# A change to a kernel

A Trainium2 kernel in raw Bass. Each change is traced through the code before it is run; then its result is given, and at the end why.

## The inputs

From the reference program:

~~~python
D_MODEL = 1024
BATCH = 1
SEQ = 512
DEPTH = 1
CTX_LEN = 256
GRID_W = 64
HEAD_DIM = 128
N_HEADS_GDN = 4
N_HEADS_RET = 4
W_GDN = N_HEADS_GDN * HEAD_DIM
W_RET = N_HEADS_RET * HEAD_DIM
MIX_WIDTH = W_GDN + W_RET
IN_COLS = 4 * W_GDN + 4 * N_HEADS_GDN + 4 * W_RET
CONV_K = 5
CHUNK = 64
D_FF = ((8 * D_MODEL + 3 * 256 - 1) // (3 * 256)) * 256
ROPE_THETA = 10000.0
ROPE_SEQ_PAIRS = 16
ROPE_ROW_PAIRS = 24
ROPE_COL_PAIRS = 24
HALF = HEAD_DIM // 2
NORM_EPS = 1e-6
DEPTH_2 = 2
D_CONV = D_MODEL
CONV_GROUPS = 8
SHORT_CONV_K = 3
D_RNN = D_MODEL
RNN_HEADS = 4
RNN_HEAD_DIM = D_RNN // RNN_HEADS
RNN_CONV_K = 4
LRU_C = 8.0
N_BRANCH = 2
D_FF_2 = 2816
D_IN = 3 * D_CONV + 2 * D_RNN + N_BRANCH * D_MODEL
SPLITS = (D_CONV, 2 * D_CONV, 3 * D_CONV, 3 * D_CONV + D_RNN, 3 * D_CONV + 2 * D_RNN)
ALPHA = (2.0 * DEPTH_2) ** 0.25
BETA = (8.0 * DEPTH_2) ** -0.25
LN_EPS = 1e-5
_drawn_inputs = setup_inputs
def setup_inputs(seed=0):
    out = dict(first_inputs(seed))
    for name, value in second_inputs(seed + 1).items():
        if name != "x":
            out[name + "_2"] = value
    return out
def setup_inputs(seed=0):
    import zlib
    import numpy as np
    out = dict(_drawn_inputs(seed))
    spreads = {}
    factors = {'gdn_norm_g': 3.252,
     'ret_norm_g': 2.932,
     'b_merge_2': 4.31,
     'rc_b_2': 3.503,
     'rg_b_2': 6.706}
    for name, (base, spread) in spreads.items():
        noise = np.random.default_rng([zlib.crc32(name.encode()), seed]).standard_normal(out[name].shape)
        drawn = base * np.exp(spread * noise) if base else spread * noise
        out[name] = jnp.asarray(drawn.astype(out[name].dtype))
    for name, factor in factors.items():
        out[name] = (out[name] * factor).astype(out[name].dtype)
    return out
~~~

## The kernel

This version passes the check below. Parts that the changes do not touch are left out, as marked.

~~~python
from contextlib import ExitStack, contextmanager
import numpy as np
import concourse.bass as bass
from concourse import mybir
F32 = mybir.dt.float32
F32R = mybir.dt.float32r
U8 = mybir.dt.uint8
ALU = mybir.AluOpType
ACT = mybir.ActivationFunctionType
P = 128
D = 1024
KT = D // P
CTX, LAT = 256, 512
TOK = CTX + LAT
H = 4
NC = TOK // P
NCC = CTX // P
FF = 2816
FT = FF // P
# ... lines 20 to 25 left out
HSCALE = float(P) ** -0.5
TILES = 8
SLOTS, RAW = 4, 2
N_PROJ = 7 * H + 1 + H
N_B1 = N_PROJ + KT + 2 * FT + FT
N_LAYER = 2 * 3 * FT + 3 * KT + 5 * H + 4 * KT + KT
N_CHUNKS = N_B1 + LAYERS * N_LAYER
N_STREAM = N_CHUNKS + SLOTS
assert N_LAYER % SLOTS == 0
ADA_M = 6 * KT
# ... lines 36 to 40 left out
    return _o - n
C_COND, C_ADAB, C_GMIX, C_GFFN = _cols(2 * KT), _cols(ADA_M), _cols(KT), _cols(KT)
C_CONV, C_GDNG, C_RETG, C_FING = _cols(12 * 5), _cols(1), _cols(1), _cols(KT)
C_DTB, C_ALOG, C_RETL = _cols(8), _cols(8), _cols(8)
C_UP, C_DOWN = _cols(1), _cols(1)
C_LAY = _o
L_SC, L_RC, L_RCB, L_RGB, L_BM, L_LNG, L_LNB, L_AP, L_C8, L_N8 = 0, 24, 56, 64, 80, 96, 120, 144, 152, 160
# ... lines 48 to 57 stand in the diff
    @property
    def now(self):
        return self.base + self.k
@contextmanager
def rounds(engine, count, *pers):
    starts = [(t.base, t.k) for t, _ in pers]
    with engine.Fori(0, count) as i:
        for t, n in pers:
            t.base, t.k = i * n + (t.base + t.k), 0
        yield i
        for t, n in pers:
            assert t.k == n, (t.k, n)
    for (t, n), (base, k) in zip(pers, starts):
        t.base, t.k = base, k + count * n
def f32(ap):
    return ap.bitcast(F32)
def build(nc, x_in, stream, ada, params, consts, masks, rope, out, upto=99):
    ctx = ExitStack()
    with ctx:
        base = 16512
        KB = 1024
# ... lines 79 to 81 left out
        acts = at("acts", 0, [P, 34, 2, LAT], F32R)
# ... lines 83 to 104 left out
        XO = 136 * KB
        X = at("X", XO, [P, KT, LAT])
        big = [at(f"big{i}", XO + i * 3104, [P, 776]) for i in range(5)]
        WO = XO + 16 * KB
        w_hi = at("w_hi", WO, [P, SLOTS, TILES, P], F32R)
        w_lo = at("w_lo", WO + 16 * KB, [P, SLOTS, TILES, P], F32R)
        raw = at("raw", WO + 32 * KB, [P, RAW, TILES, P])
        MO = WO + 40 * KB
        ident = at("ident", MO, [P, P])
        ones = at("ones", MO + 512, [P, P])
# ... lines 115 to 123 left out
        epsc = at("epsc", so + 64 + 8 * ADA_M + 192, [P, 8])
        to = (so + 64 + 8 * ADA_M + 224 + 31) // 32 * 32
        tmp = [at(f"tmp{i}", to + i * 2 * KB, [P, LAT]) for i in range(4)]
# ... lines 127 to 133 left out
        ps = [ctx.enter_context(nc.psum_tensor(f"ps{i}", [P, 512], F32)) for i in range(8)]
        pair = lambda j: (acts[:, j, 0, :], acts[:, j, 1, :])
        def sem(name):
            return ctx.enter_context(nc.semaphore(name))
# ... lines 138 to 156 left out
        s_done = sem("done")
        s_dve = sem("dve")
# ... lines 159 to 175 left out
        s_hg = sem("hg")
        s_hh = sem("hh")
        s_hhi = sem("hhi")
        s_hi = sem("hi")
        s_hid = sem("hid")
# ... lines 181 to 190 left out
        s_lo = sem("lo")
        s_m2 = sem("m2")
        s_merge = sem("merge")
        s_mg = sem("mg")
        s_mh = sem("mh")
        s_mlo = sem("mlo")
        s_mod = sem("mod")
        s_msq = sem("msq")
        s_na = [sem(f"na{d}") for d in range(2)]
        s_nwT = [sem(f"nwT{d}") for d in range(2)]
        s_out = sem("out")
        s_pre = sem("pre")
        s_pread = sem("pread")
        s_prm = sem("prm")
        s_prod = sem("prod")
        s_qadd = sem("qadd")
# ... lines 207 to 220 left out
        s_rv = sem("rv")
        s_sig = sem("sig")
        s_sil = sem("sil")
        s_silu = sem("silu")
        s_spa = sem("spa")
        s_sq = sem("sq")
        s_sqadd = sem("sqadd")
        s_sqx = sem("sqx")
        s_ss = sem("ss")
        s_stat = sem("stat")
        s_std = sem("std")
        s_std0 = sem("std0")
        s_turn = sem("turn")
        s_turned = sem("turned")
        s_var = sem("var")
        s_vn = [sem(f"vn{d}") for d in range(2)]
        s_vp = [sem(f"vp{d}") for d in range(2)]
        s_wT = [sem(f"wT{d}") for d in range(2)]
        s_xc = sem("xc")
        s_xcf = sem("xcf")
        s_xch = sem("xch")
        s_xhi = sem("xhi")
        s_xin = sem("xin")
        s_xlo = sem("xlo")
        s_xn = sem("xn")
        s_xr = sem("xr")
        s_xres = sem("xres")
        s_y = sem("y")
        s_ya = sem("ya")
        s_yaf = sem("yaf")
        s_yah = sem("yah")
        s_yb = sem("yb")
# ... lines 253 to 255 left out
        items = [(kind, h) for kind in ("k", "v", "rk", "rq", "q", "z", "rg") for h in range(H)] + [("ab", 0)]
        WHOLE, CONV, NORMED, ROPED = ("k", "v", "rk", "ab"), ("k", "v", "q"), ("k", "q"), ("rk", "rq")
        count = lambda kinds: [sum(k in kinds for k, _ in items[:i + 1]) for i in range(len(items))]
        n_aux, n_c, n_conv = count(NORMED + ROPED), count(CONV + ROPED), count(CONV)
        n_last_rope = max(i for i, (k, _) in enumerate(items) if k in ROPED)
        pbuf = lambda j: big[j % 2]
# ... lines 262 to 268 stand in the diff
        def _(sp):
            sp.dma_start(prm[:, :], params).then_inc(s_prm, 16)
            sp.dma_start(xin[:, :, :], x_in).then_inc(s_xin, 16)
            def load_ada(g):
                if g >= ADA_GROUPS:
                    sp.wait_ge(s_ada_done, ADA_GROUP * (g - ADA_GROUPS + 1))
# ... lines 275 to 280 left out
            sp.dma_start(tmp[3][:, :], consts[:, 5 * P:9 * P]).then_inc(s_rm4, 16)
            sp.dma_start(ident[:, :], consts[:, 0:P]).then_inc(s_cst, 16)
            sp.dma_start(ones[:, :], consts[:, P:2 * P]).then_inc(s_cst, 16)
# ... lines 284 to 287 left out
            def load_chunk(n, slot):
                sp.dma_start(raw[:, slot, :, :].rearrange("p k n -> p (k n)"),
                             stream[bass.ds(n, 1), :, :].rearrange("a p n -> (a p) n")).then_inc(s_raw[slot], 16)
# ... lines 291 to 296 left out
            with rounds(sp, body, (split, RAW)) as i:
                for s in range(RAW):
                    sp.wait_ge(s_lo, split.up())
                    load_chunk(i * RAW + RAW + s, s)
            for n in range(RAW + body * RAW, N_STREAM):
                sp.wait_ge(s_lo, split.up())
                load_chunk(n, n % RAW)
        @block.gpsimd
        def _(pool):
            hi = Tally()
            def low_part(slot):
                pool.wait_ge(s_hi, hi.up())
                nc.gpsimd.tensor_tensor(w_lo[:, slot, :, :], raw[:, slot % RAW, :, :],
                                        f32(w_hi[:, slot, :, :]), ALU.subtract).then_inc(s_lo, 1)
# ... lines 311 to 316 left out
        def _(pe):
            mm = nc.tensor.matmul
            slot = [0]
            n_hi, n_lo = Tally(), Tally()
            def chunk(outs):
                s = slot[0] % SLOTS
                slot[0] += 1
                pe.wait_ge(s_hi, n_hi.up())
                for k in range(TILES):
                    for o, xh, xl, start, stop in outs(k):
                        mm(o, w_hi[:, s, k, :], xh, start=start, stop=False, skip_group_check=True)
                        mm(o, w_hi[:, s, k, :], xl, start=False, stop=False, skip_group_check=True)
                pe.wait_ge(s_lo, n_lo.up())
                for k in range(TILES):
                    for o, xh, xl, start, stop in outs(k):
                        last = mm(o, w_lo[:, s, k, :], xh, start=False, stop=stop, skip_group_check=True)
                last.then_inc(s_done, 1)
# ... lines 334 to 345 left out
            mm(ps[1][:, :], ones[:, :], big[2][:, CTX:TOK], start=True, stop=True).then_inc(s_ss, 1)
            pe.wait_ge(s_mod, 1)
            for i, (kind, h) in enumerate(items + [(None, 0)] * 2):
# ... lines 349 to 361 left out
                if i >= 2:
                    kind, h = items[i - 2]
                    j = i - 2
                    if kind in NORMED + ROPED:
# ... lines 366 to 369 left out
                        src = cbuf(j) if kind in NORMED else pbuf(j)
# ... lines 371 to 387 left out
            for q in range(H):
# ... lines 389 to 392 left out
                for t in range(NC):
                    for kk in range(2):
# ... lines 395 to 397 left out
                        xh, xl = (h1[:, k, a, t * P:(t + 1) * P] for a in range(2))
# ... lines 399 to 409 left out
            for j, (src, c) in enumerate(turned):
# ... lines 411 to 414 left out
                src = {"k": kT, "v": vfm, "rk": rkT}[src]
# ... lines 416 to 551 left out
            for j in range(2 * H):
                if j == 0:
                    pe.wait_ge(s_go[0], 4)
                    pe.wait_ge(s_go[1], 4)
                if j >= 2:
                    pe.wait_ge(s_hread, j - 1)
                pe.wait_ge(s_hsq, j + 1)
# ... lines 559 to 586 stand in the diff
                        acts[:, 8 + k, 1, :] if isinstance(k, int) else acts[:, bass.ds(k + 8, 1), 1, :]
                    pe.wait_ge(s_hid, n_hid.up())
                    pe.wait_ge(s_hi, n_hi.up())
                    for i, m in enumerate(seq):
                        if a and i == 4:
                            pe.wait_ge(s_prod, n_prod.now + 2)
# ... lines 593 to 631 stand in the diff
                    if h == 0:
                        pe.wait_ge(s_ya, n_mix["ya"].now)
                    if h:
                        pe.wait_ge(s_gelu, n_mix["gate"].up(2))
                    for j in range(4):
                        chunk(x_outs(ps[j]))
                    if h:
                        pe.wait_ge(s_sig, n_mix["half"].up())
                    pe.wait_ge(s_xc, n_mix["xc"].up(2))
                    def gates(t):
                        g, m, k = t // 4, (t // 2) % 2, t % 2
                        return [(ps[4 + 2 * g + m][:, :], *pair(32 + k), k == 0, k == 1)]
                    chunk(gates)
                n_mix["gate"].up(2)
                n_mix["half"].up(1)
                banks_read = (n_mix["gate"].now, n_mix["half"].now)
                ready = n_mix["yb"].up(KT)
                with rounds(pe, 4, (n_hi, 8), (n_lo, 8), (n_mix["merge"], 2)):
                    for j in range(2):
                        if j == 0:
                            pe.wait_ge(s_ya, n_mix["ya"].now)
                            pe.wait_ge(s_yb, ready)
                            pe.wait_ge(s_gelu, banks_read[0])
                            pe.wait_ge(s_sig, banks_read[1])
                        pe.wait_ge(s_merge, n_mix["merge"].up())
                        b = 4 * j
                        chunk(lambda k: [(ps[b][:, :], *pair(8 + k), k == 0, k == KT - 1)])
# ... lines 659 to 669 stand in the diff
            A = nc.scalar.activation
            step = Tally()
            def link(ins):
                ins.then_inc(s_act, 1)
                act.wait_ge(s_act, step.up())
            slot = [0]
            loaded, used = [Tally(), Tally()], Tally()
            def hi_part():
                s = slot[0] % SLOTS
                slot[0] += 1
                act.wait_ge(s_raw[s % RAW], loaded[s % RAW].up(16))
                A(w_hi[:, s, :, :], raw[:, s % RAW, :, :], ACT.Copy).then_inc(s_hi, 1)
            def done():
                act.wait_ge(s_done, used.up())
                hi_part()
            chunks = lambda n: ((used, n), (loaded[0], 8 * n), (loaded[1], 8 * n))
# ... lines 686 to 688 left out
            for k in range(KT):
                if k >= 2:
                    act.wait_ge(s_sqadd, k - 1)
                A(big[k % 2][:, 0:TOK], xin[:, k, :], ACT.Square).then_inc(s_sq, 1)
# ... lines 693 to 695 left out
            A(big[3][:, CTX:TOK], ps[1][:, :], ACT.Sqrt, scale=1.0 / D, bias=epsc[:, 0:1]).then_inc(s_std0, 1)
# ... lines 697 to 702 left out
            for i in range(n + 2):
                if i < n:
# ... lines 705 to 727 left out
                    elif kind in ROPED:
# ... lines 729 to 733 left out
                        act.sem_inc(s_pread, 1)
                        act.sem_inc(s_aux_in, 1)
# ... lines 736 to 743 left out
                if 0 <= j < n and items[j][0] in CONV:
                    kind, h = items[j]
                    act.wait_ge(s_cdone, n_c[j])
                    dst, c = {"k": kT, "q": qT, "v": vfm}[kind], cbuf(j)
# ... lines 748 to 799 left out
            A(tok[:, 6, :], ps[7][:, 192:240], ACT.Exp).then_inc(s_eG, 1)
# ... lines 801 to 813 left out
            for s in range(NC):
                both = [(d, order[d][s], 4 * d, gt[d]) for d in range(2)]
                for d, c, b, t in both:
                    act.wait_ge(s_dm[d], s + 1)
                    A(t[0][:, :, :], t[0][:, :, :], ACT.Exp).then_inc(s_e[d], 1)
                    if c >= NCC:
                        if s > NCC:
                            act.wait_ge(s_god[d], s - NCC)
                        A(t[6][:, :, :].rearrange("p h n -> p (h n)"), ps[b][:, :], ACT.Exp).then_inc(s_eg[d], 1)
# ... lines 823 to 838 left out
                for d, c, b, t in both:
                    act.wait_ge(s_wT[d], s + 1)
                    A(t[7][:, :, :].rearrange("p h n -> p (h n)"), ps[b][:, :], ACT.Copy,
                      scale=-1.0).then_inc(s_nwT[d], 1)
# ... lines 843 to 846 left out
            act.dma_start(X[:, :, :], x_in[:, :, CTX:TOK]).then_inc(s_xres, 16)
            for j in range(2 * H):
                src = (ogdn if j < H else oret)[:, j % H, :]
                if j >= 2:
                    act.wait_ge(s_hss, j - 1)
                A(tmp[j % 2][:, :], src, ACT.Square).then_inc(s_hsq, 1)
# ... lines 853 to 856 left out
                if j < H:
                    A(tmp[2][:, :], a[:, :], ACT.Sqrt, scale=1.0 / P, bias=epsc[:, 0:1]).then_inc(s_hstd, 1)
                else:
                    A(tmp[2][:, :], b[:, :], ACT.Square, scale=1.0 / P).then_inc(s_hm2, 1)
                    act.wait_ge(s_hvar, j - H + 1)
                    A(tmp[2][:, :], tmp[2][:, :], ACT.Sqrt, bias=epsc[:, 0:1]).then_inc(s_hstd, 1)
                act.wait_ge(s_yf, j + 1)
# ... lines 864 to 883 stand in the diff
                      ACT.Copy).then_inc(s_xhi, 1)
            def ffn():
                with rounds(act, FT // 2, *chunks(4), (prod, 2)) as i:
                    for j in range(2):
                        done()
                        A(tmp[0][:, :], ps[2 * j][:, :], ACT.Silu).then_inc(s_silu, 1)
                        done()
                        act.wait_ge(s_prod, 2 + prod.up())
                        A(acts[:, bass.ds(i * 2 + (8 + j), 1), 0, :], tmp[1][:, :], ACT.Copy).then_inc(s_hh, 1)
# ... lines 893 to 913 stand in the diff
                    A(mt[0][:, 0:LAT], ps[b][:, :], ACT.Copy).then_inc(s_cs, 1)
                    done()
                    done()
                    act.wait_ge(s_yaf, yaf.up())
                    A(acts[:, 8 + f, 0, :], mt[3][:, 0:LAT], ACT.Copy).then_inc(s_yah, 1)
                def rows(h, j):
                    done()
                    A(mt[j][:, 3:LAT + 3], ps[j][:, :], ACT.Copy).then_inc(s_xr, 1)
                def split_rows():
                    for j in range(2):
                        act.wait_ge(s_xcf, xcf.up())
                        A(acts[:, 32 + j, 0, :], mt[2 + j][:, 0:LAT], ACT.Copy).then_inc(s_xch, 1)
                def split_h(h):
                    for j in range(2):
                        act.wait_ge(s_hg, hg.up())
                        A(acts[:, 16 + 2 * h + j, 0, :], mt[4 + j][:, 0:LAT], ACT.Copy).then_inc(s_ybh, 1)
                def roots():
                    act.wait_ge(s_m2, m2.up())
                    for j in range(2):
                        A(mt[8 + j][:, 0:LAT], mt[8 + j][:, 0:LAT], ACT.Sqrt).then_inc(s_root, 1)
                for h in range(H):
# ... lines 935 to 939 left out
                    for j in range(2):
# ... lines 941 to 943 left out
                        if h:
                            act.wait_ge(s_yb, yb.up())
                        A(mt[4 + j][:, 0:LAT], ps[2 + j][:, :], ACT.Gelu_apprx_tanh).then_inc(s_gelu, 1)
                    done()
                    for j in range(2):
                        f = 2 * h + j
                        A(mt[6 + j][:, 0:LAT], ps[4 + j][:, :], ACT.Sigmoid, bias=lay[:, L_RGB + f:L_RGB + f + 1])
                        last = A(mt[8 + j][:, 0:LAT], ps[6 + j][:, :], ACT.Sigmoid,
                                 bias=lay[:, L_RGB + KT + f:L_RGB + KT + f + 1])
                    last.then_inc(s_sig, 1)
                    act.wait_ge(s_sig, sig.up())
                    for j in range(2):
                        f = 2 * h + j
                        A(mt[10 + j][:, 0:LAT], mt[8 + j][:, 0:LAT], ACT.Exp, scale=lay[:, L_C8 + f:L_C8 + f + 1])
                        A(mt[12 + j][:, 0:LAT], mt[8 + j][:, 0:LAT], ACT.Tanh,
                          scale=lay[:, L_N8 + f:L_N8 + f + 1]).then_inc(s_ath, 1)
                roots()
                split_h(H - 1)
                yb.up(2)
                with rounds(act, 4, *chunks(8), (merge, 2)) as i:
                    for j in range(2):
                        b, m = 4 * j, i * 2 + j
                        done()
                        done()
                        A(tmp[0][:, :], ps[b + 1][:, :], ACT.Sigmoid,
                          bias=lay[:, bass.ds(m + L_BM, 1)]).then_inc(s_mg, 1)
                        done()
                        done()
                        A(tmp[1][:, :], ps[b + 3][:, :], ACT.Sigmoid,
# ... lines 973 to 983 stand in the diff
        def _(dve):
            V = nc.vector
            TT, TS, STT, CP = V.tensor_tensor, V.tensor_scalar, V.scalar_tensor_tensor, V.tensor_copy
            step = Tally()
            def link(ins):
                ins.then_inc(s_dve, 1)
                dve.wait_ge(s_dve, step.up())
            flat = lambda t: t[:, :, :].rearrange("p h n -> p (h n)")
            for j, v in ((0, EPS), (1, P * EPS), (2, 0.0), (3, 0.0), (4, LN_EPS)):
                last = V.memset(epsc[:, j:j + 1], v)
# ... lines 994 to 999 stand in the diff
            for k in range(KT):
                dve.wait_ge(s_sq, k + 1)
                if k == 0:
                    CP(acc[:, 0:TOK], big[0][:, 0:TOK]).then_inc(s_sqadd, 1)
                else:
                    dve.wait_ge(s_sqadd, k)
                    TT(acc[:, 0:TOK], acc[:, 0:TOK], big[k % 2][:, 0:TOK], ALU.add).then_inc(s_sqadd, 1)
            dve.wait_ge(s_sqadd, KT)
            dve.sem_inc(s_acc, 1)
            dve.wait_ge(s_prm, 16)
            dve.wait_ge(s_ada_done, ADA_M)
            link(TT(mod[:, :, :], ps[0][:, 0:2 * ADA_M].rearrange("p (m v) -> p m v", v=2),
                    prm[:, C_ADAB:C_ADAB + ADA_M].unsqueeze(2).to_broadcast([P, ADA_M, 2]), ALU.add))
# ... lines 1013 to 1017 left out
            dve.sem_inc(s_mod, 1)
            for k in range(KT):
# ... lines 1020 to 1022 left out
                TS(b[:, CTX:TOK], xin[:, k, CTX:TOK], coef[:, 0, k:k + 1], mod[:, k, 0:1], ALU.mult,
                   ALU.add).then_inc(s_hval, 1)
                dve.wait_ge(s_hhi, k + 1)
                TT(h1[:, k, 1, :], b[:, 0:TOK], f32(h1[:, k, 0, :]), ALU.subtract).then_inc(s_h1, 1)
            n = len(items)
            for i in range(n + 2):
                if i < n and items[i][0] in CONV + ROPED:
# ... lines 1030 to 1046 left out
                    else:
                        if n_c[i] == 2 * H + 1:
                            dve.wait_ge(s_rope, 16)
                        dst, o, m = (rkT, 0, TOK) if kind == "rk" else (rqT, 2 * TOK, LAT)
                        TT(dst[:, h, :], b[:, 0:m], rope_sb[:, o:o + m], ALU.mult).then_inc(s_cdone, 1)
# ... lines 1052 to 1054 left out
                if j >= 0 and items[j][0] in NORMED:
                    kind, h = items[j]
                    dst, m = (kT, TOK) if kind == "k" else (qT, LAT)
                    dve.wait_ge(s_aux_read, n_aux[j])
                    link(V.reciprocal(big[4][:, 0:m], big[4][:, 0:m]))
                    TT(dst[:, h, :], dst[:, h, :], big[4][:, 0:m], ALU.mult).then_inc(s_fin, 1)
                if j >= 0 and items[j][0] in ROPED:
# ... lines 1062 to 1064 left out
                    if kind == "rk":
                        TT(c[:, 0:CTX], ps[5][:, 0:CTX], rope_sb[:, TOK:TOK + CTX], ALU.mult)
                        TT(c[:, CTX:TOK], ps[4][:, :], rope_sb[:, TOK + CTX:2 * TOK], ALU.mult).then_inc(s_aux_read, 1)
                        dst, m = rkT, TOK
                    else:
                        TT(c[:, 0:LAT], ps[4][:, :], rope_sb[:, 2 * TOK + LAT:], ALU.mult).then_inc(s_aux_read, 1)
                        dst, m = rqT, LAT
                    dve.wait_ge(s_aux_read, n_aux[j])
                    TT(dst[:, h, :], dst[:, h, :], c[:, 0:m], ALU.add).then_inc(s_fin, 1)
# ... lines 1074 to 1120 left out
            for j, (src, c) in enumerate(turned):
                dve.wait_ge(s_turn, j + 1)
                dst = {"k": ktok, "v": vtok, "rk": rktok}[src]
# ... lines 1124 to 1157 left out
            def merge(dst, d, rows, lev, src):
# ... lines 1159 to 1216 left out
            for j in range(2 * H):
                src = (ogdn if j < H else oret)[:, j % H, :]
# ... lines 1219 to 1221 left out
                if j >= H:
                    dve.wait_ge(s_hm2, j - H + 1)
                    STT(tmp[2][:, :], a[:, :], 1.0 / P, tmp[2][:, :], ALU.mult, ALU.subtract).then_inc(s_hvar, 1)
                    dve.wait_ge(s_hvar, j - H + 1)
                    link(STT(src, b[:, :], -1.0 / P, src, ALU.mult, ALU.add))
                dve.wait_ge(s_hstd, j + 1)
                link(V.reciprocal(tmp[2][:, :], tmp[2][:, :]))
                link(TT(src, src, tmp[2][:, :], ALU.mult))
                dve.sem_inc(s_hread, 1)
                STT(tmp[3][:, :], src, gn, z, ALU.mult, ALU.mult).then_inc(s_yf, 1)
                dve.wait_ge(s_yf, j + 1)
# ... lines 1233 to 1239 stand in the diff
                for i, k in enumerate([*seq, None]):
                    if k is not None:
                        ready(i)
                        residual(k).then_inc(s_pre, 1)
                        pre.up()
                    if i == 1:
                        dve.wait_ge(s_sqx, sqx.up())
                        CP(q, tmp[0][:, :]).then_inc(s_qadd, 1)
                        qadd.up()
                    elif i > 1:
                        dve.wait_ge(s_sqx, sqx.up())
                        dve.wait_ge(s_qadd, qadd.now)
# ... lines 1252 to 1280 stand in the diff
                if i < KT - 1:
                    dve.wait_ge(s_out, out_t.up())
                else:
                    dve.wait_ge(s_done, done.up())
            def hidden():
                with rounds(dve, FT // 2, (done, 4), (silu, 2), (prod, 2), (hh, 2), (hid, 2)) as i:
                    for j in range(2):
                        dve.wait_ge(s_hid, hid.now)
                        dve.wait_ge(s_silu, silu.up())
                        dve.wait_ge(s_done, done.up(2))
                        TT(tmp[1][:, :], tmp[0][:, :], ps[2 * j + 1][:, :], ALU.mult).then_inc(s_prod, 1)
                        dve.wait_ge(s_prod, 2 + prod.up())
                        dve.wait_ge(s_hh, hh.up())
                        TT(acts[:, bass.ds(i * 2 + (8 + j), 1), 1, :], tmp[1][:, :],
                           f32(acts[:, bass.ds(i * 2 + (8 + j), 1), 0, :]), ALU.subtract).then_inc(s_hid, 1)
                        hid.up()
                done.up(FT - 1)
            def modulated(part):
                return lambda k: STT(X[:, k, :], ps[k][:, :], mod[:, KT * part + k, 0:1], X[:, k, :],
# ... lines 1300 to 1313 stand in the diff
                       (gelu, KT), (yaf, KT), (xcf, KT), (m2, H), (hg, KT), (merged, KT), (ya, KT), (mlo, KT), (hid, 44),
                       (xlo, 24), (step, LAYER_STEPS)]
            def scaled_x():
                dve.wait_ge(s_xlo, xlo.now)
                for k in range(KT):
                    last = TS(X[:, k, :], X[:, k, :], ALPHA, None, ALU.mult)
                last.then_inc(s_dve, 1)
                step.up()
            def ln(j):
                c = lambda base: (lambda k: lay[:, base + KT * j + k:base + KT * j + k + 1])
                return dict(g=c(L_LNG), b=c(L_LNB))
            half = lambda k: STT(X[:, k, :], ps[k][:, :], 0.5, X[:, k, :], ALU.mult, ALU.add)
            whole = lambda k: TT(X[:, k, :], X[:, k, :], ps[k][:, :], ALU.add)
            with rounds(dve, LAYERS, *tallies) as l:
# ... lines 1328 to 1334 left out
                for f in range(KT):
                    b = 3 * (f % 2)
                    dve.wait_ge(s_cs, cs.up())
                    dve.wait_ge(s_done, done.up(2))
# ... lines 1339 to 1343 left out
                    dve.wait_ge(s_done, done.up())
                    dve.wait_ge(s_ya, ya.now)
                    TT(mt[3][:, 0:LAT], y, ps[b + 2][:, :], ALU.mult).then_inc(s_yaf, 1)
                    dve.wait_ge(s_yaf, yaf.up())
                    dve.wait_ge(s_yah, yah.up())
                    TT(acts[:, 8 + f, 1, :], mt[3][:, 0:LAT], f32(acts[:, 8 + f, 0, :]), ALU.subtract).then_inc(s_ya, 1)
# ... lines 1350 to 1353 left out
                for h in range(H + 1):
# ... lines 1355 to 1377 left out
                    if h < H:
                        dve.wait_ge(s_xcf, xcf.now)
                        for j in range(2):
                            dve.wait_ge(s_xch, xch.up())
                            TT(acts[:, 32 + j, 1, :], mt[2 + j][:, 0:LAT], f32(acts[:, 32 + j, 0, :]),
                               ALU.subtract).then_inc(s_xc, 1)
                    if h:
                        dve.wait_ge(s_hg, hg.now)
                        for j in range(2):
                            p = 16 + 2 * (h - 1) + j
                            dve.wait_ge(s_ybh, ybh.up())
                            TT(acts[:, p, 1, :], mt[4 + j][:, 0:LAT], f32(acts[:, p, 0, :]),
                               ALU.subtract).then_inc(s_yb, 1)
                    if h < H:
                        dve.wait_ge(s_sig, sig.up())
# ... lines 1393 to 1402 left out
                        dve.wait_ge(s_m2, m2.up())
                done.up(5 * H)
                with rounds(dve, 4, (done, 8), (mg, 4), (merged, 2), (mh, 2), (mlo, 2), (step, 4)) as i:
                    for j in range(2):
# ... lines 1407 to 1410 left out
                        dve.wait_ge(s_done, done.up(4))
                        link(TT(tmp[1][:, :], tmp[1][:, :], ps[b + 2][:, :], ALU.mult))
                        dve.wait_ge(s_mlo, mlo.now)
                        TT(tmp[2][:, :], tmp[0][:, :], tmp[1][:, :], ALU.add).then_inc(s_merge, 1)
                        dve.wait_ge(s_merge, 2 + merged.up())
                        dve.wait_ge(s_mh, mh.up())
                        p = i * 2 + (24 + j)
                        TT(acts[:, bass.ds(p, 1), 1, :], tmp[2][:, :], f32(acts[:, bass.ds(p, 1), 0, :]),
                           ALU.subtract).then_inc(s_mlo, 1)
# ... lines 1420 to 1426 left out
def _tiles(w):
    k, m = w.shape
    return w.reshape(k // P, P, m // P, P).transpose(2, 1, 0, 3).reshape(m // P, P, -1)
# ... lines 1430 to 1433 left out
def _stream(a):
    out = np.zeros((N_STREAM, P, TILES * P), np.float32)
    at = [0]
    def put(chunks):
        n = len(chunks)
        out[at[0]:at[0] + n] = chunks
        at[0] += n
    def put_ffn(w1, w2):
        n = w1.shape[1] // 2
        put(np.stack([_tiles(w1[:, :n]), _tiles(w1[:, n:])], 1).reshape(2 * FT, P, -1))
        put(_rows(w2))
    w = a["w_in"][0]
    W = H * P
    for c in (W, 2 * W, 4 * W + 16 + W, 4 * W + 16, 0, 3 * W, 4 * W + 16 + 3 * W):
        put(_tiles(w[:, c:c + W]))
    gates = np.zeros((D, P), np.float32)
    gates[:, 0:16] = w[:, 4 * W:4 * W + 16]
# ... lines 1451 to 1457 stand in the diff
        b, c, v, xr, yr, ga, gb = (_tiles(a["w_in_2"][l][:, i * D:(i + 1) * D]) for i in range(7))
        put(np.stack([c, v, b], 1).reshape(3 * KT, P, -1))
        for h in range(H):
            put(xr[2 * h:2 * h + 2])
            put(yr[2 * h:2 * h + 2])
            g = a["rg_w_2"][l][:, h].reshape(2, 2, P, 2, P)
            put(g.transpose(2, 0, 3, 1, 4).reshape(1, P, -1))
        put(np.stack([_tiles(a["w_out_conv_2"][l]), ga, _tiles(a["w_out_rnn_2"][l]), gb], 1).reshape(4 * KT, P, -1))
        put(_tiles(a["w_o_2"][l]))
        put_ffn(a["ffn_w1_2"][l, 1], a["ffn_w2_2"][l, 1])
    assert at[0] == N_CHUNKS
    return out
def _params(a):
    p = np.zeros((P, C_W), np.float32)
    def put(at, v):
        p[:, at:at + v.shape[1]] = v
# ... lines 1474 to 1491 left out
def _constants():
# ... lines 1493 to 1498 left out
    row = np.broadcast_to(i[None, :] + 1.0, (P, P)).astype(np.float32)
# ... lines 1500 to 1517 left out
    scale = np.float32(HSCALE)
# ... lines 1519 to 1544 left out
~~~

## The check

Each version is built for the chip and then run in the instruction-level simulator with its race detector on. The run must end, and the outputs must be finite and agree with the reference within bounds. A version can fail by a data race, a semaphore race, a deadlock, NaN or inf, wrong values, a read of memory that it has not written, or a refusal by the build. The simulator fills memory that was never written with NaN and refuses most reads of bytes that still belong to an earlier tile.

## Change 1, to the kernel above

~~~diff
--- before.py
+++ after.py
@@ -48,10 +48,11 @@
 L_W = 168
 C_W = C_LAY + LAYERS * L_W
 LAYER_STEPS = 157
+DOWN = (4, 5, 6, 7, 0, 1, 2, 3)
 N_SP = NC * 8 + 8 + LAYERS * KT
 class Tally:
-    def __init__(self):
-        self.base, self.k = 0, 0
+    def __init__(self, start=0):
+        self.base, self.k = start, 0
     def up(self, n=1):
         self.k += n
         return self.base + self.k
@@ -262,7 +263,6 @@
         cbuf = lambda j: big[2 + j % 2]
         turned = [(kind, c) for kind in ("k", "v", "rk") for c in range(NC)]
         order = (list(range(NC)), list(range(NCC))[::-1] + list(range(NCC, NC))[::-1])
-        DOWN = (4, 5, 6, 7, 0, 1, 2, 3)
         mats = tmp[3][:, :].rearrange("p (a n) -> p a n", a=4)
         block = ctx.enter_context(nc.Block())
         @block.sync
@@ -559,28 +559,52 @@
                 src = ogdn if j < H else oret
                 mm(ps[2 * (j % 2)][:, :], ones[:, :], tmp[j % 2][:, :], start=True, stop=True)
                 mm(ps[2 * (j % 2) + 1][:, :], ones[:, :], src[:, j % H, :], start=True, stop=True).then_inc(s_hss, 1)
-            n_pre, n_q, n_x, n_prod, n_hid = Tally(), Tally(), Tally(), Tally(), Tally()
+            n_pre, n_q, n_x, n_prod, n_hid = Tally(), Tally(), Tally(), Tally(), Tally(1)
             def x_outs(bank, wait=None):
                 return lambda k: [(bank[:, :], *pair(k), k == 0, k == KT - 1)]
-            def norm_sums(seq, mean=True):
-                for i, k in enumerate(seq):
-                    pe.wait_ge(s_pre, n_pre.up())
-                    if mean:
-                        mm(ps[seq[0]][:, :], ones[:, :], X[:, k, :], start=(i == 0), stop=(i == KT - 1),
-                           skip_group_check=True)
+            def opening(banks, ready, first=0):
+                slots = [(slot[0] + j) % SLOTS for j in range(SLOTS)]
+                slot[0] += SLOTS
+                pe.wait_ge(s_hi, n_hi.up(SLOTS))
+                pe.wait_ge(s_lo, n_lo.up(SLOTS))
+                def tile(j, k):
+                    xh, xl = pair(first + k)
+                    o, s = ps[banks[j]][:, :], slots[j]
+                    mm(o, w_hi[:, s, k, :], xh, start=(k == 0), stop=False, skip_group_check=True)
+                    mm(o, w_hi[:, s, k, :], xl, start=False, stop=False, skip_group_check=True)
+                    return mm(o, w_lo[:, s, k, :], xh, start=False, stop=(k == KT - 1), skip_group_check=True)
+                for k in range(KT - 2):
+                    ready()
+                    for j in range(SLOTS):
+                        tile(j, k)
+                for j in range(SLOTS):
+                    for k in (KT - 2, KT - 1):
+                        if j == 0:
+                            ready()
+                        last = tile(j, k)
+                    last.then_inc(s_done, 1)
+            def x_ready():
+                pe.wait_ge(s_xlo, n_x.up())
+            def normed(seq, product, mean=True):
+                for i in range(KT + 2):
+                    if i < KT:
+                        product(i, seq[i])
+                    if i >= 2:
+                        pe.wait_ge(s_pre, n_pre.up())
+                        if mean:
+                            mm(ps[seq[0]][:, :], ones[:, :], X[:, seq[i - 2], :], start=(i == 2),
+                               stop=(i == KT + 1), skip_group_check=True)
                 pe.wait_ge(s_qadd, n_q.up(KT))
                 mm(ps[seq[1]][:, :], ones[:, :], tmp[2][:, :], start=True, stop=True).then_inc(s_stat, 1)
             def ffn(mean=True):
-                ready = n_x.up(KT)
-                with rounds(pe, FT // 2, (n_hi, 4), (n_lo, 4), (n_prod, 2)):
+                pe.wait_ge(s_prod, n_prod.up(2))
+                opening((0, 1, 2, 3), x_ready)
+                with rounds(pe, FT // 2 - 1, (n_hi, 4), (n_lo, 4), (n_prod, 2)):
                     for j in range(2):
-                        if j == 0:
-                            pe.wait_ge(s_xlo, ready)
                         pe.wait_ge(s_prod, n_prod.up())
                         chunk(x_outs(ps[2 * j]))
                         chunk(x_outs(ps[2 * j + 1]))
-                first = [True]
-                def down(k, seq, a, b, tiles=False):
+                def down(k, seq, a):
                     s = slot[0] % SLOTS
                     slot[0] += 1
                     hh, hl = acts[:, 8 + k, 0, :] if isinstance(k, int) else acts[:, bass.ds(k + 8, 1), 0, :], \
@@ -593,39 +617,57 @@
                         mm(ps[m][:, :], w_hi[:, s, m, :], hh, start=a, stop=False, skip_group_check=True)
                         mm(ps[m][:, :], w_hi[:, s, m, :], hl, start=False, stop=False, skip_group_check=True)
                     pe.wait_ge(s_lo, n_lo.up())
-                    for i, m in enumerate(seq):
-                        last = mm(ps[m][:, :], w_lo[:, s, m, :], hh, start=False, stop=b, skip_group_check=True)
-                        if b and i < KT - 1:
-                            last.then_inc(s_out, 1)
+                    for m in seq:
+                        last = mm(ps[m][:, :], w_lo[:, s, m, :], hh, start=False, stop=False, skip_group_check=True)
                     last.then_inc(s_done, 1)
                 seq = DOWN
-                down(0, seq, True, False)
-                down(1, seq, False, False)
+                down(0, seq, True)
+                down(1, seq, False)
                 with rounds(pe, 4, (n_hi, 4), (n_lo, 4), (n_hid, 4)) as i:
                     for j in range(4):
-                        down(i * 4 + (2 + j), seq, False, False)
-                for k in range(18, FT):
-                    down(k, seq, False, k == FT - 1)
-                norm_sums(seq, mean)
-            pe.wait_ge(s_y, KT)
-            for m in range(KT):
-                chunk(x_outs(ps[m]))
-            norm_sums(range(KT), mean=False)
+                        down(i * 4 + (2 + j), seq, False)
+                for k in range(18, FT - 2):
+                    down(k, seq, False)
+                slots = [(slot[0] + j) % SLOTS for j in range(2)]
+                slot[0] += 2
+                pe.wait_ge(s_hid, n_hid.up(2))
+                pe.wait_ge(s_hi, n_hi.up(2))
+                pe.wait_ge(s_lo, n_lo.up(2))
+                def product(i, m):
+                    for j, s in enumerate(slots):
+                        hh, hl = pair(8 + FT - 2 + j)
+                        mm(ps[m][:, :], w_hi[:, s, m, :], hh, start=False, stop=False, skip_group_check=True)
+                        mm(ps[m][:, :], w_hi[:, s, m, :], hl, start=False, stop=False, skip_group_check=True)
+                        last = mm(ps[m][:, :], w_lo[:, s, m, :], hh, start=False, stop=(j == 1),
+                                  skip_group_check=True)
+                    if i < KT - 1:
+                        last.then_inc(s_out, 1)
+                    else:
+                        last.then_inc(s_done, 2)
+                normed(seq, product, mean)
+            n_y = Tally()
+            def product(i, m):
+                if i == 0:
+                    opening(DOWN[:4], lambda: pe.wait_ge(s_y, n_y.up()))
+                elif i >= SLOTS:
+                    chunk(x_outs(ps[m]))
+            normed(DOWN, product, mean=False)
             ffn(mean=False)
             if upto < 5:
                 return
-            n_mix = {q: Tally() for q in ("ya", "xc", "yb", "merge", "half", "gate")}
+            n_mix = {q: Tally() for q in ("xc", "yb", "merge", "half", "gate")}
+            n_mix["ya"], n_mix["mlo"] = Tally(1), Tally(1)
             tallies = [(n_hi, N_LAYER), (n_lo, N_LAYER), (n_pre, 24), (n_q, 24), (n_x, 24), (n_prod, 44),
                        (n_hid, 44), (n_mix["ya"], KT), (n_mix["xc"], KT), (n_mix["yb"], KT),
-                       (n_mix["merge"], KT), (n_mix["half"], H), (n_mix["gate"], KT)]
+                       (n_mix["merge"], KT), (n_mix["half"], H), (n_mix["gate"], KT), (n_mix["mlo"], KT)]
             with rounds(pe, LAYERS, *tallies):
                 ffn()
-                pe.wait_ge(s_xlo, n_x.up(KT))
-                for f in range(KT):
+                opening((0, 1, 2, 3), x_ready)
+                for f in range(1, KT):
                     b = 3 * (f % 2)
                     if f >= 2:
                         pe.wait_ge(s_ya, n_mix["ya"].up())
-                    for j in range(3):
+                    for j in range(f == 1, 3):
                         chunk(x_outs(ps[b + j]))
                 n_mix["ya"].up(2)
                 for h in range(H):
@@ -659,11 +701,13 @@
                         chunk(x_outs(ps[b + 1]))
                         chunk(lambda k: [(ps[b + 2][:, :], *pair(16 + k), k == 0, k == KT - 1)])
                         chunk(x_outs(ps[b + 3]))
-                pe.wait_ge(s_merge, n_mix["merge"].now + 2)
-                pe.wait_ge(s_mlo, n_mix["merge"].now)
-                for m in range(KT):
-                    chunk(lambda k: [(ps[m][:, :], *pair(24 + k), k == 0, k == KT - 1)])
-                norm_sums(range(KT))
+                pe.wait_ge(s_merge, n_mix["merge"].now + 1)
+                def product(i, m):
+                    if i == 0:
+                        opening((0, 1, 2, 3), lambda: pe.wait_ge(s_mlo, n_mix["mlo"].up()), first=24)
+                    elif i >= SLOTS:
+                        chunk(lambda k: [(ps[m][:, :], *pair(24 + k), k == 0, k == KT - 1)])
+                normed(range(KT), product)
                 ffn()
         @block.scalar
         def _(act):
@@ -864,20 +908,26 @@
                 A(acts[:, j, 0, :], tmp[3][:, :], ACT.Copy).then_inc(s_yh, 1)
             pre, qadd, xn = Tally(), Tally(), Tally()
             stat, var, prod = Tally(), Tally(), Tally()
-            def norm(seq, mean=True, keep=False):
+            def norm(seq, mean=True, keep=False, chunks_behind=0):
+                A(epsc[:, 7:8], epsc[:, 0:1], ACT.Ln)
                 for i, k in enumerate(seq):
+                    if not chunks_behind:
+                        done()
                     act.wait_ge(s_pre, pre.up())
                     if i >= 2:
                         act.wait_ge(s_qadd, qadd.up())
                     A(tmp[i % 2][:, :], X[:, k, :], ACT.Square).then_inc(s_sqx, 1)
                 qadd.up(2)
+                for _ in range(chunks_behind):
+                    done()
                 act.wait_ge(s_stat, stat.up())
                 if mean:
                     A(tmp[0][:, :], ps[seq[0]][:, :], ACT.Square, scale=1.0 / D).then_inc(s_msq, 1)
                     act.wait_ge(s_var, var.up())
-                    A(tmp[1][:, :], tmp[1][:, :], ACT.Sqrt, bias=epsc[:, 4:5]).then_inc(s_std, 1)
+                    link(A(tmp[1][:, :], tmp[1][:, :], ACT.Ln, bias=epsc[:, 4:5]))
                 else:
-                    A(tmp[1][:, :], ps[seq[1]][:, :], ACT.Sqrt, scale=1.0 / D, bias=epsc[:, 0:1]).then_inc(s_std, 1)
+                    link(A(tmp[1][:, :], ps[seq[1]][:, :], ACT.Ln, scale=1.0 / D, bias=epsc[:, 0:1]))
+                A(tmp[1][:, :], tmp[1][:, :], ACT.Exp, scale=-0.5).then_inc(s_std, 1)
                 for k in range(KT):
                     act.wait_ge(s_xn, xn.up())
                     A(acts[:, k, 0, :], (tmp[2 + k % 2][:, :] if keep else X[:, k, :]),
@@ -893,21 +943,18 @@
                 with rounds(act, FT // SLOTS, *chunks(SLOTS)):
                     for _ in range(SLOTS):
                         done()
-                for _ in range(FT % SLOTS):
-                    done()
-            for m in range(KT):
-                done()
-            norm(range(KT), mean=False, keep=True)
+            assert FT % SLOTS == 2
+            norm(DOWN, mean=False, keep=True)
             ffn()
-            norm(DOWN, mean=False)
+            norm(DOWN, mean=False, chunks_behind=2)
             if upto < 5:
                 return
             yaf, xcf, sig, m2, hg, yb, merge = (Tally() for _ in range(7))
             tallies = [*chunks(N_LAYER), (pre, 24), (qadd, 24), (xn, 24), (stat, 3), (var, 3), (prod, 44),
-                       (yaf, KT), (xcf, KT), (sig, H), (m2, H), (hg, KT), (yb, KT), (merge, KT)]
+                       (yaf, KT), (xcf, KT), (sig, H), (m2, H), (hg, KT), (yb, KT), (merge, KT), (step, 3)]
             with rounds(act, LAYERS, *tallies):
                 ffn()
-                norm(DOWN)
+                norm(DOWN, chunks_behind=2)
                 for f in range(KT):
                     b = 3 * (f % 2)
                     done()
@@ -973,11 +1020,9 @@
                           bias=lay[:, bass.ds(m + (L_BM + KT), 1)]).then_inc(s_mg, 1)
                         act.wait_ge(s_merge, 2 + merge.up())
                         A(acts[:, bass.ds(m + 24, 1), 0, :], tmp[2][:, :], ACT.Copy).then_inc(s_mh, 1)
-                for _ in range(KT):
-                    done()
                 norm(range(KT))
                 ffn()
-                norm(DOWN)
+                norm(DOWN, chunks_behind=2)
             act.dma_start(out, X[:, :, :]).then_inc(s_res, 16)
             act.wait_ge(s_res, 16)
         @block.vector
@@ -994,6 +1039,8 @@
             last.then_inc(s_eps, 1)
             dve.sem_inc(s_prod, 2)
             dve.sem_inc(s_merge, 2)
+            for free in (s_hid, s_ya, s_mlo):
+                dve.sem_inc(free, 1)
             dve.wait_ge(s_cst, 64)
             link(CP(lmask[:, :, :].rearrange("p a n -> p (a n)"), masks_in[:, :]))
             acc = big[2]
@@ -1233,7 +1280,8 @@
                 dve.wait_ge(s_yh, j + 1)
                 TT(acts[:, j, 1, :], tmp[3][:, :], f32(acts[:, j, 0, :]), ALU.subtract).then_inc(s_y, 1)
             done, sqx, stat, msq = Tally(), Tally(), Tally(), Tally()
-            std, xhi, silu, hh, out_t, prod, pre, qadd, xn, var, hid, xlo = (Tally() for _ in range(12))
+            std, xhi, silu, hh, out_t, prod, pre, qadd, xn, var, xlo = (Tally() for _ in range(11))
+            hid = Tally(1)
             def norm(seq, residual, ready, mean=True, g=None, b=None, keep=False):
                 q = tmp[2][:, :]
                 dve.wait_ge(s_dve, step.now)
@@ -1252,29 +1300,39 @@
                         TT(q, q, tmp[(i - 1) % 2][:, :], ALU.add).then_inc(s_qadd, 1)
                         qadd.up()
                 dve.wait_ge(s_stat, stat.up())
-                mb = ps[seq[0]][:, :]
+                r, nm = tmp[1][:, :], tmp[3][:, :]
                 if mean:
+                    TS(nm, ps[seq[0]][:, :], -1.0 / D, None, ALU.mult)
                     dve.wait_ge(s_msq, msq.up())
                     STT(tmp[1][:, :], ps[seq[1]][:, :], 1.0 / D, tmp[0][:, :], ALU.mult, ALU.subtract).then_inc(s_var, 1)
                     var.up()
                 dve.wait_ge(s_std, std.up())
+                dve.wait_ge(s_pre, pre.now)
                 if mean:
                     dve.wait_ge(s_var, var.now)
-                link(V.reciprocal(tmp[1][:, :], tmp[1][:, :]))
-                dve.wait_ge(s_pre, pre.now)
-                for k in range(KT):
-                    if keep and k:
-                        dve.wait_ge(s_xlo, xlo.now)
-                    dst = tmp[2 + k % 2][:, :] if keep else X[:, k, :]
-                    src = X[:, k, :]
-                    if mean:
-                        link(STT(X[:, k, :], mb, -1.0 / D, X[:, k, :], ALU.mult, ALU.add))
-                    link(TT(dst, src, tmp[1][:, :], ALU.mult))
-                    TS(dst, dst, g(k), b(k) if b else None, ALU.mult, *([ALU.add] if b else [])).then_inc(s_xn, 1)
-                    dve.wait_ge(s_xn, xn.up())
-                    dve.wait_ge(s_xhi, xhi.up())
-                    TT(acts[:, k, 1, :], dst, f32(acts[:, k, 0, :]), ALU.subtract).then_inc(s_xlo, 1)
-                    xlo.up()
+                    link(TT(nm, nm, r, ALU.mult))
+                row = lambda k: tmp[2 + k % 2][:, :] if keep else X[:, k, :]
+                for k in range(KT + 1):
+                    if k < KT:
+                        if keep and k > 1:
+                            dve.wait_ge(s_xlo, xlo.now)
+                        last = TT(row(k), X[:, k, :], r, ALU.mult)
+                    if k:
+                        if k < KT:
+                            last.then_inc(s_dve, 1)
+                        dve.wait_ge(s_xn, xn.now)
+                        dve.wait_ge(s_xhi, xhi.up())
+                        TT(acts[:, k - 1, 1, :], row(k - 1), f32(acts[:, k - 1, 0, :]), ALU.subtract).then_inc(s_xlo, 1)
+                        xlo.up()
+                    if k < KT:
+                        if k == 0:
+                            last.then_inc(s_dve, 1)
+                        dve.wait_ge(s_dve, step.up())
+                        if mean:
+                            link(TT(row(k), row(k), nm, ALU.add))
+                        TS(row(k), row(k), g(k), b(k) if b else None, ALU.mult,
+                           *([ALU.add] if b else [])).then_inc(s_xn, 1)
+                        xn.up()
             def chunk_ready(_):
                 dve.wait_ge(s_done, done.up())
             def down_ready(i):
@@ -1300,14 +1358,15 @@
                                      ALU.mult, ALU.add)
             done.up(N_PROJ)
             dve.wait_ge(s_xres, 16)
-            norm(range(KT), modulated(2), chunk_ready, mean=False, keep=True,
+            norm(DOWN, modulated(2), chunk_ready, mean=False, keep=True,
                  g=lambda k: coef[:, 2, k:k + 1], b=lambda k: mod[:, 3 * KT + k, 0:1])
             hidden()
             norm(DOWN, modulated(5), down_ready, mean=False, g=lambda k: prm[:, C_FING + k:C_FING + k + 1])
             if upto < 5:
                 return
             cs, yah, xr, xch, ybh, sig, ath, root, mg, mh, gelu = (Tally() for _ in range(11))
-            yaf, xcf, m2, hg, merged, ya, mlo = (Tally() for _ in range(7))
+            yaf, xcf, m2, hg, merged = (Tally() for _ in range(5))
+            ya, mlo = Tally(1), Tally(1)
             tallies = [(done, N_LAYER), (sqx, 24), (stat, 3), (msq, 3), (std, 3), (xhi, 24), (silu, 44), (hh, 44),
                        (out_t, 14), (prod, 44), (pre, 24), (qadd, 24), (xn, 24), (var, 3), (cs, KT), (yah, KT),
                        (xr, KT), (xch, KT), (ybh, KT), (sig, H), (ath, KT), (root, KT), (mg, 2 * KT), (mh, KT),
@@ -1451,7 +1510,7 @@
     put(_tiles(gates))
     rv = w[:, 4 * W + 16 + 2 * W:4 * W + 16 + 3 * W]
     put(rv.reshape(4, 2, P, W).transpose(0, 2, 1, 3).reshape(4, P, -1))
-    put(_tiles(a["w_out"][0]))
+    put(_tiles(a["w_out"][0])[list(DOWN)])
     put_ffn(a["w_ffn_in"][0], a["w_ffn_out"][0])
     for l in range(LAYERS):
         put_ffn(a["ffn_w1_2"][l, 0], a["ffn_w2_2"][l, 0])
~~~

### Trace

1. Hunks in order.
- `DOWN` moves to module level; `Tally` gains `start`.
- PE: `n_hid` starts at 1. New `opening` takes four slots at once, k-major. `normed` interleaves products with the mean matmuls into `ps[seq[0]]`. `ffn` opens on banks 0-3, and its last two down chunks merge into `product` (`s_done` += 2).
- PE: w_out runs on `DOWN` banks. `ya` and `mlo` start at 1. The conv phase opens on banks 0-3. The `s_merge` wait goes from `+ 2` to `+ 1`. The w_o product opens on banks 0-3.
- ACT: `norm` gets a dummy `Ln` into `epsc[:, 7:8]`, `done()` moves inside, Sqrt becomes Ln then Exp, and `(step, 3)` is added.
- DVE: one free increment each on `s_hid`, `s_ya`, `s_mlo`. `norm` is rewritten with `nm = tmp[3]` and a skewed row loop.
- Stream: the w_out tiles are permuted by `DOWN`.

2. Do the chunk counts balance? FT = 22. PE ffn: 4 + 10·4 = 44 up chunks; down 2 + 16 + 2 + 2 = 22. ACT does 44 + 5·4 = 64 `done()` in `ffn` and 2 in `chunks_behind`. `n_prod`: 2 + 20 = 22, so 44 per layer. `n_hid`: 20 + 2 = 22. Conv: 4 + 2 + 18 = 24 chunks; `ya.up()` 6 + 2 = 8. `mlo`: `ready()` runs 6 + 2 = 8 times. The printed `rounds` assertions hold.

3. DVE `step` against `LAYER_STEPS = 157`, which is unchanged. Old mean norm: 1 reciprocal link + 8·2 = 17. New: 1 link on `nm` + 8·(1 `step.up()` + 1 link) = 17. ACT adds one `link` per norm, three per layer, matching `(step, 3)`. These agree.

4. Does `opening` deadlock on weights? It needs four `hi` and four `lo` chunks. ACT stays four chunks ahead once it has run `done()` for all earlier chunks. The prologue of four `hi_part` calls is left out, but `N_STREAM = N_CHUNKS + SLOTS` fits it. With `chunks_behind=2`, ACT's two `done()` follow the squares and precede `s_xhi`, so the next `opening` is fed. In the w_out norm, ACT's `done()` i frees chunk i+4 before `s_pre` i. PE's order is opening, pre 1, pre 2, chunk 4, pre 3, and DVE's residual 0 needs only `s_done` for bank 4. No cycle forms.

5. The free increments. `s_hid` = 1 + number of lo parts written. `down(0)` waits for 2, which is one lo part, as before the offset. DVE's `hid.now` = 1 is met by its own increment. The final `n_hid.up(2)` = 23 covers all 22 parts. For `s_mlo`, tile k waits k + 2, which is lo part 24+k. For `s_ya`, f = 2 waits 2, meaning ya(0) is done and banks 0-2 are read. The first `dve.wait_ge(s_ya, ya.now)` is 1 and is met. The offsets are consistent.

6. PSUM reuse at each `opening`.
- ffn and conv openings start on banks 0-3 after `s_xlo` for k = 0, which follows DVE's `wait_ge(s_pre, pre.now)`, so every residual read is complete. Stats after `DOWN` norms sit in banks 4 and 5.
- After `normed(range(KT))` the stats sit in banks 0 and 1. ACT's read of `ps[0]` precedes `s_msq`, and DVE's reads of `ps[0]` and `ps[1]` complete before `link(TT(nm, nm, r))`, ahead of `s_xlo`.
- In the conv opening, bank 3 gets chunk 3 (f = 1, j = 0), and `range(f == 1, 3)` skips it. The order is right.
- w_o opening: the last merge pair uses banks 0-3 (j = 0) and 4-7 (j = 1). `s_merge` at `now + 1` = 9 = 2 + 7 merges, so merge 6 has read banks 0-3. Banks 4-7 are written only after the opening's last `ready()` at `s_mlo` = 9, which follows merge 7. Closed.
- w_out opening on banks 4-7 waits `s_y` ≥ 1; the head-norm loop uses banks 0-3, which are written only after `s_y` = 8.

7. Mean matmul in `normed`. At i = 2 it starts on `ps[seq[0]]` after `s_pre` 1, the completion of residual 0, which read that bank. It reads `X[:, seq[i-2], :]` after that row's `s_pre`. `ps[seq[1]]` is written after `s_qadd`, long after residual 1. `s_out` counts 7 per ffn, and the last row waits `s_done` after `done.up(FT - 1)`, which is the 22nd count, delivered by `+= 2`. ACT's first trailing `done()` waits for value 21 of this phase and is met by the jump from 20 to 22; one increment meets it.

8. DVE row loop. `TT(row(k))` increments `s_dve`, and the wait `step.up()` precedes the add and the `TS`. The lo part of k−1 waits `s_xn` and `s_xhi`. With `keep`, row 2 reuses `tmp[2]`. At that point `xlo.now` counts lo(0), issued at k = 1, and lo(0) followed ACT's read via `s_xhi`. Closed. `r = tmp[1]` is ACT's Exp output, waited on through `s_std`. The arithmetic exp(−0.5·ln v) = v^−0.5 and x·r + (−mean·r) both match the old form.

9. `nm = tmp[3]`: who touched it last? `TS(nm, ...)` precedes the `STT` whose `s_var` DVE waits on before reading `nm`. The Trainium skill's page "PSUM — Partial Sum Buffer" states the VectorE queue is strict FIFO. Before the first mean norm the last earlier `tmp[3]` use is the `keep` rows, which are long since waited on. Whether `mt` overlaps `tmp` is in lines left out.

10. Neighbours on the mean bank. After `s_stat`, ACT runs `A(tmp[0][:, :], ps[seq[0]][:, :], ACT.Square, scale=1.0 / D).then_inc(s_msq, 1)`. DVE, after the same `s_stat`, runs `TS(nm, ps[seq[0]][:, :], -1.0 / D, None, ALU.mult)` and only then `dve.wait_ge(s_msq, msq.up())`. Is anything between them? Both are released by one increment, and both read all 128 partitions of bank 4 (layer 0, first `norm(DOWN)`), or bank 0 for the w_o norm. In the old code DVE read `mb` only after `s_msq` and `s_std`. The same page states that two engines on one bank and quadrant at once collide, reads against reads included, and that colliding readers get wrong data. No line orders this pair. This is a PSUM bank conflict between ScalarE and VectorE, first met in layer 0's first mean norm.

11. The dummy `A(epsc[:, 7:8], epsc[:, 0:1], ACT.Ln)` reads column 0, memset to EPS, so the result is finite. It has no increment. Repeated writes to column 7 are separated by ACT's later `link` in each norm, and no printed line reads that column. In the layer norms the variance plus `LN_EPS` is positive, so Ln is finite.

12. Stream permutation. Chunk j holds w_out tile `DOWN[j]`. The opening writes banks 4-7 with chunks 0-3, and i = 4..7 write `ps[0..3]`. DVE's residual order `DOWN` matches, so bank m holds tile m.

13. Weighing. The counts, slots, offsets and values close in steps 2-9, 11 and 12. The one open finding is step 10: unordered ACT and DVE reads of `ps[seq[0]]`, present on every mean norm, with both engines woken by the same `s_stat`. The forecast is a PSUM bank conflict reported as a race. A pass follows only if the detector ignores two reads of one bank.

Verdict before the run: it fails with a data race (chance of passing: 27 in 100).

### Result

The version failed with a data race.

~~~text
PsumBankConflict: PSUM bank conflict (core 0): Activation READ(ps4) and the earlier DVE READ(ps4) both use PSUM bank 4, partitions 0-31, and nothing orders them: the earlier instruction is DVE instruction #831 and engine Activation is only synchronized with DVE instructions through #830.
Prior Instruction I-11574 : DVE TensorScalarPtr wait:S[stat]>=R[DVE_tmp_11571] out=[dt.float32@tmp3_97_set:[[512, 128], [1, 512]]] in=[dt.float32@ps4_set:[[512, 128], [1, 512]], -0.0009765625] op0=AluOpType.mult reverse0=False op1=AluOpType.bypass reverse1=False apply_transpose=False is_tensor_scalar_addr=False is_scalar_tensor_tensor=False is_tensor_tensor_scan=False negate_second_output=False 
Current Instruction I-9091 : ACT Activation wait:S[stat]>=R[Activation_tmp_9088] out=[dt.float32@tmp0_94_set:[[512, 128], [1, 512]]] in=[dt.float32@ps4_set:[[512, 128], [1, 512]], 0, 0.0009765625, 0] func=ActivationFunctionType.Square  update:S[msq]++1
~~~

## Trying a fix

Step 10 found it: I-11574, DVE #831, is the TS into tmp3; I-9091 is ACT's Square of the same ps4, with DVE known only through #830. The TS must follow s_msq, which counts the finished Square; the shared helper mends every mean norm.

~~~diff
--- before.py
+++ after.py
@@ -1303,6 +1303,6 @@
                 r, nm = tmp[1][:, :], tmp[3][:, :]
                 if mean:
+                    dve.wait_ge(s_msq, msq.up())
                     TS(nm, ps[seq[0]][:, :], -1.0 / D, None, ALU.mult)
-                    dve.wait_ge(s_msq, msq.up())
                     STT(tmp[1][:, :], ps[seq[1]][:, :], 1.0 / D, tmp[0][:, :], ALU.mult, ALU.subtract).then_inc(s_var, 1)
                     var.up()
~~~

With the swap, ACT's Square has finished reading the mean bank before DVE's TS reads it. ACT then waits for s_var, which the STT behind the TS raises, so no cycle forms and the wait before the product of nm and r still covers the TS. No count changes. The remaining risk is a fault in a later phase that the early stop hid, such as the conv or w_o opening, or an overlap in left-out lines. Chance of passing: 82 in 100.

The patched version passed the check.

The run confirms that waiting on `s_msq` before the `TS` settles the conflict and that no later phase hid a second fault in this check; the patched version was not run on a chip. The patch cures the fault: ACT's read of the mean bank ends before DVE's begins. The `TS` could also stand behind the `STT`, but with the `s_var` increment still on the `STT`, `nm` would then need its own wait.

## Why change 1 failed

The rule that decides the case comes from the Trainium skill's page "PSUM — Partial Sum Buffer", and the check applies it: two engines must not access one bank and quadrant at once, two reads included. Before the change DVE read `mb` only after `s_msq` and `s_std`, and `s_msq` fires when the Square completes. A chip could be affected if the two reads overlap: that page reports the collision error and mostly wrong data for colliding readers (not run here).

The trace in hindsight. The forecast was right, and step 10 decided it. Step 4 rested on the left-out prologue of `hi_part` calls, and step 6's claim about banks 0-3 in the head-norm loop rested on partly left-out waits. Step 9 left the overlap of `mt` and `tmp` open; the patched version keeps `nm = tmp[3]`, so any overlap does no harm in that run, though the pass does not show whether the two overlap. The failing run settles step 13's doubt: the detector refuses two engines' unordered reads of one bank and quadrant.

To carry over. When an engine's read or write of a PSUM bank is moved ahead of a wait, list which other engines access the same quadrants of that bank with nothing left to order them against it. Two engines that nothing orders, such as two released by one increment, can collide on a bank and quadrant even when both only read.
